# A change to a kernel

A Trainium2 kernel in raw Bass. Each change is traced through the code before it is run; then its result is given, and at the end why.

## The inputs

From the reference program:

~~~python
D_MODEL = 1024
BATCH = 1
SEQ = 256
DEPTH = 2
GRID_W = 64
CTX_LEN = 256
ROPE_BASE = 10000.0
EPS = 1e-6
N_MOD = 6
N_EVEN = (DEPTH + 1) // 2
N_ODD = DEPTH // 2
ATTN_BLK = 128
CONV_W = 4
CONV_PAD = (2, 1)
MLA_HEADS = 8
MLA_NOPE = 64
MLA_ROPE = 32
MLA_QK = MLA_NOPE + MLA_ROPE
MLA_V = 64
MLA_Q_RANK = 384
MLA_KV_RANK = 256
LRU_WIDTH = 512
LRU_BLOCKS = 8
LRU_BLOCK_DIM = LRU_WIDTH // LRU_BLOCKS
LRU_C = 8.0
AB_IN = MLA_Q_RANK + MLA_KV_RANK + MLA_ROPE + 2 * LRU_WIDTH
AB_OUT = MLA_HEADS * MLA_V + LRU_WIDTH
SWA_HEADS = 8
SWA_KV_HEADS = 2
SWA_HD = 64
WINDOW = 128
SSD_HEADS = 8
SSD_HD = 64
SSD_INNER = SSD_HEADS * SSD_HD
SSD_STATE = 128
SSD_GROUPS = 2
SSD_CHUNK = 128
SSD_CONV_DIM = SSD_INNER + 2 * SSD_GROUPS * SSD_STATE
CD_IN = SWA_HEADS * SWA_HD + 2 * SWA_KV_HEADS * SWA_HD + SSD_INNER + SSD_CONV_DIM + 2 * SSD_HEADS
CD_OUT = SWA_HEADS * SWA_HD + SSD_INNER
N_EXPERTS = 32
N_GROUPS = 4
EXPERTS_PER_GROUP = N_EXPERTS // N_GROUPS
TOP_K = 2
~~~

The reference program's inputs, by name, type and shape:

~~~text
x: float32 [1, 256, 1024]
c: float32 [1, 1024]
ctx: float32 [1, 256, 1024]
c_ctx: float32 [1024]
ada_w: float32 [2, 1024, 6144]
ada_b: float32 [2, 6144]
norm1_g: float32 [2, 1024]
norm2_g: float32 [2, 1024]
ab_w_in: float32 [1, 1024, 1696]
ab_w_out: float32 [1, 1024, 1024]
mla_q_norm_g: float32 [1, 384]
mla_w_q_up: float32 [1, 384, 768]
mla_kv_norm_g: float32 [1, 256]
mla_w_kv_up: float32 [1, 256, 1024]
mla_q_head_g: float32 [1, 96]
mla_k_head_g: float32 [1, 96]
lru_conv_w: float32 [1, 4, 512]
lru_conv_b: float32 [1, 512]
lru_w_a: float32 [1, 2, 8, 64, 64]
lru_b_a: float32 [1, 2, 512]
lru_w_x: float32 [1, 2, 8, 64, 64]
lru_b_x: float32 [1, 2, 512]
lru_lambda: float32 [1, 2, 512]
cd_w_in: float32 [1, 1024, 2320]
cd_w_out: float32 [1, 1024, 1024]
swa_q_head_g: float32 [1, 64]
swa_k_head_g: float32 [1, 64]
swa_sink: float32 [1, 8]
ssd_conv_w: float32 [1, 4, 1024]
ssd_conv_b: float32 [1, 1024]
ssd_a_log: float32 [1, 2, 8]
ssd_dt_bias: float32 [1, 2, 8]
ssd_d: float32 [1, 2, 8]
ssd_norm_g: float32 [1, 512]
router_w: float32 [1024, 32]
router_b: float32 [32]
moe_w_gate: float32 [2, 32, 1024, 512]
moe_w_up: float32 [2, 32, 1024, 512]
moe_w_down: float32 [2, 32, 512, 1024]
~~~

## The kernel

This version passes the check below. Parts that the changes do not touch are left out, as marked.

~~~python
import numpy as np
from contextlib import ExitStack
import concourse.bass as bass
from concourse import mybir
F32 = mybir.dt.float32
I32 = mybir.dt.int32
U32 = mybir.dt.uint32
ALU = mybir.AluOpType
ACT = mybir.ActivationFunctionType
AX = mybir.AxisListType
P = 128
D = 1024
KC = D // P
SEQ = 256
NT = 4
LT = SEQ // P
T = NT * P
NMOD = 6
EPS = 1e-6
BANK = 512
QR, KVR, RP = 384, 256, 32
NH, NOPE, QK, VD = 8, 64, 96, 64
# ... lines 23 to 27 left out
NE, NG, EPG, TOPK, DE = 32, 4, 8, 2, 512
MB = 32
MAXB = [(n * TOPK) // MB + NE for n in (2 * SEQ, SEQ)]
CB = P // MB
BIG = 1.0e30
class Chain:
    def __init__(self, engine, sem):
        self.engine, self.sem, self.n = engine, sem, 0
    def step(self, ins):
        self.n += 1
        ins.then_inc(self.sem, 1)
        self.engine.wait_ge(self.sem, self.n)
    def go(self, ins):
        self.n += 1
        ins.then_inc(self.sem, 1)
    def wait(self):
        self.engine.wait_ge(self.sem, self.n)
def cut(region, offset, *dims):
    n = int(np.prod(dims))
    flat = region[:, offset:offset + n]
    if len(dims) == 1:
        return flat
    names = "abcd"[:len(dims)]
    spec = f"p ({' '.join(names)}) -> p {' '.join(names)}"
    return flat.rearrange(spec, **{k: v for k, v in zip(names[1:], dims[1:])})
class Core:
    def __init__(self, nc, ctx, ins, outs):
        self.nc, self.ctx, self.i, self.o = nc, ctx, ins, outs
        self.n_sem, self.stage_sems = 0, []
        def sb(name, n, dt=F32, rows=P):
            return ctx.enter_context(nc.sbuf_tensor("sb_" + name, [rows, n], dt))
# ... lines 59 to 61 left out
        self.ht_flat = sb("ht", NT * D)
        self.scr = sb("scratch", 15360)
        self.x = cut(self.x_flat, 0, NT, D)
        self.h = cut(self.h_flat, 0, NT, D)
        self.ht = cut(self.ht_flat, 0, KC, T)
        self.ident = sb("ident", P)
        self.cols_ab = sb("cols_ab", 49)
        self.cols_cd = sb("cols_cd", 44)
        self.stat = sb("stat", 184)
        self.bound = sb("bound", 34, I32, 1)
        self.slot = sb("slot", 2 * NT, U32)
        self.wsel = sb("wsel", 2 * NT)
        self.ps = [ctx.enter_context(nc.psum_tensor(f"bank{b}", [P, BANK], F32)) for b in range(8)]
        self.mod = nc.dram_tensor("mod", [2, 2 * NMOD * D], F32).ap()
        self.sorted_out = nc.dram_tensor("sorted_out", [(MAXB[0] + 1) * MB, D], F32).ap()
# ... lines 77 to 88 left out
            def _(pool):
                self.nc.clear_and_free_semaphores(self.stage_sems)
        self.stage_sems = []
    def bank(self, b, *dims):
        return cut(self.ps[b], 0, *dims)
class Modulation:
# ... lines 95 to 102 left out
        self.bias = tables[:, 0:self.n * P]
# ... lines 104 to 107 left out
    def preset_tables(self, done):
        self.c.nc.gpsimd.memset(self.bias, 0.0).then_inc(done, 1)
        self.c.nc.gpsimd.memset(self.gain, 1.0).then_inc(done, 1)
    def spread_columns(self, done):
        step, v = self.c.dve_chain.step, self.c.nc.vector
# ... lines 113 to 116 left out
    def load_weights(self, engine, a, done):
        layer, ch = self.chunks[a]
# ... lines 119 to 122 left out
    def load_tables(self, engine, done):
        i, Q = self.c.i, self.Q
        for q in range(Q):
            at = 0
            for layer, lo, hi in self.segments:
                src = i["ada_b"][layer].rearrange("(ch q n) -> q ch n", q=Q, n=P)[q]
                engine.dma_start(self.rows_of(self.bias, q, at, at + hi - lo), src[lo:hi].partition_broadcast(2)).then_inc(done, 16)
                at += hi - lo
            for pair in range(len(self.scales) // 2):
                layer, ch = self.chunks[self.scales[2 * pair]]
# ... lines 133 to 141 left out
    def finish(self, a, bank, done):
        v = self.c.nc.vector
        part = self.bias[:, a * P:(a + 1) * P]
        last = v.tensor_tensor(part, self.c.ps[bank][:, 0:P], part, ALU.add)
# ... lines 146 to 150 left out
    def store(self, engine, done):
        for q in range(self.Q):
            at = 0
            for layer, lo, hi in self.segments:
                dst = self.c.mod[:, layer * NMOD * D:(layer + 1) * NMOD * D].rearrange("s (ch q n) -> q s ch n", q=self.Q, n=P)[q]
                engine.dma_start(dst[:, lo:hi], self.rows_of(self.bias, q, at, at + hi - lo)).then_inc(done, 16)
                at += hi - lo
def first_stage(c, md):
# ... lines 159 to 173 left out
    streams = [(c.ident[:], i["ident"]), (c.x[:, 0:LT, :], i["x"].rearrange("b (t p) d -> p (b t) d", p=P)),
# ... lines 175 to 179 left out
    with nc.Block() as block:
        @block.sync
        def _(sp):
            sp.dma_start(cond[:, 0, :], i["c"].rearrange("b (p k) -> p (b k)", k=KC)).then_inc(cond_in, 16)
            sp.dma_start(cond[:, 1, :], i["c_ctx"].rearrange("(p k) -> p k", k=KC)).then_inc(cond_in, 16)
            for a in range(md.n):
                if a >= len(md.ring):
                    sp.wait_ge(product, a - len(md.ring) + 1)
                md.load_weights(sp, a, w_in[a])
            sp.wait_ge(row_done, md.n)
            md.store(sp, stored)
            sp.wait_ge(stored, 16 * md.Q * len(md.segments))
        @block.gpsimd
        def _(pool):
            md.preset_tables(preset)
        @block.scalar
        def _(act):
            act.wait_ge(cond_in, 32)
            nc.scalar.activation(md.silu[:, :, :], cond[:, :, :], ACT.Silu).then_inc(cond_ready, 1)
            act.wait_ge(preset, 2)
            md.load_tables(act, tables_in)
            for dst, src in vectors + streams:
                act.dma_start(dst, src).then_inc(loaded, 16)
            act.wait_ge(tables_in, 16 * md.n_loads)
            act.wait_ge(loaded, n_setup)
        @block.tensor
        def _(pe):
            pe.wait_ge(columns, 1)
            for a in range(md.n):
                pe.wait_ge(w_in[a], 16)
                md.product(a, a).then_inc(product, 1)
            pe.wait_ge(loaded, n_setup)
            nc.tensor.transpose(c.ps[4][:, 0:49], ab, c.ident[0:49, 0:49])
            nc.tensor.transpose(c.ps[4][:, 64:108], cd, c.ident[0:44, 0:44]).then_inc(rows_t, 1)
        @block.vector
        def _(dve):
            dve.wait_ge(cond_ready, 1)
            md.spread_columns(columns)
            dve.wait_ge(tables_in, 16 * md.n_loads)
            for a in range(md.n):
                dve.wait_ge(product, a + 1)
                md.finish(a, a, row_done)
            dve.wait_ge(rows_t, 1)
            c.dve_chain.step(nc.vector.tensor_copy(c.cols_ab[:], c.ps[4][:, 0:49]))
            c.dve_chain.step(nc.vector.tensor_copy(c.cols_cd[:], c.ps[4][:, 64:108]))
def mod_row(c, stream, layer, slot, n=1):
    at = (layer * NMOD + slot) * D
    return c.mod[stream, at:at + n * D].partition_broadcast(P)
def norm_stage(c, layer, half, tiles, prefetch=None, at=0):
    nc = c.nc
    streams = sorted({t // LT for t in tiles})
    gs = [cut(c.scr, at + s * 2 * D, 2, D) for s in range(2)]
    ss = c.stat[:, 0:NT]
    n = len(tiles)
    mod_in, sums, mean, root, h_ready, turned, ht_ready = (
        c.sem(x) for x in ("mod_in", "square_sums", "mean_ready", "root_ready", "h_ready", "h_turned", "ht_ready"))
    with nc.Block() as block:
        @block.sync
        def _(sp):
            for s in streams:
                sp.dma_start(gs[s].rearrange("p a b -> p (a b)"), mod_row(c, s, layer, 3 * half, 2)).then_inc(mod_in, 16)
            if prefetch:
                prefetch(sp)
        @block.scalar
        def _(act):
            for t in tiles:
                nc.scalar.activation(c.h[:, t, :], c.x[:, t, :], ACT.Square, accum_out=ss[:, t:t + 1]).then_inc(sums, 1)
            act.wait_ge(mean, 1)
            nc.scalar.activation(ss[:, 0:n], ss[:, 0:n], ACT.Sqrt).then_inc(root, 1)
            for t in tiles:
                act.wait_ge(turned, t + 1)
                for q in range(2):
                    b = 2 * (t % 2) + q
                    last = nc.scalar.activation(c.ht[:, 4 * q:4 * q + 4, t * P:(t + 1) * P], c.bank(b, 4, P), ACT.Copy)
                    last.then_inc(ht_ready, 1)
        @block.vector
        def _(dve):
            dve.wait_ge(sums, n)
            nc.vector.tensor_scalar(ss[:, 0:n], ss[:, 0:n], 1.0 / D, EPS, ALU.mult, ALU.add).then_inc(mean, 1)
            dve.wait_ge(root, 1)
            c.dve_chain.step(nc.vector.reciprocal(ss[:, 0:n], ss[:, 0:n]))
            dve.wait_ge(mod_in, 16 * len(streams))
            for t in tiles:
                g = gs[t // LT]
                c.dve_chain.step(nc.vector.scalar_tensor_tensor(c.h[:, t, :], c.x[:, t, :], ss[:, t:t + 1], g[:, 1, :],
                                                                ALU.mult, ALU.mult))
                nc.vector.tensor_tensor(c.h[:, t, :], c.h[:, t, :], g[:, 0, :], ALU.add).then_inc(h_ready, 1)
        @block.tensor
        def _(pe):
            for t in tiles:
                pe.wait_ge(h_ready, t + 1)
                if t >= 2:
                    pe.wait_ge(ht_ready, 2 * (t - 1))
                for k in range(KC):
                    b = 2 * (t % 2) + k // 4
                    last = nc.tensor.transpose(c.bank(b, 4, P)[:, k % 4, :], c.h[:, t, k::KC], c.ident[:])
                last.then_inc(turned, 1)
def load_chunk(c, sp, w_dram, w_in, chunk_of, ch):
    c0, n = chunk_of[ch]
    sp.dma_start(cut(c.ring[1], (ch % 3) * KC * BANK, KC, n),
                 w_dram.rearrange("o (p k) n -> p (o k) n", k=KC)[:, :, c0:c0 + n]).then_inc(w_in[ch % 3], 16)
def softplus_head(c, x, e):
    nc, step = c.nc, c.dve_chain.step
# ... lines 283 to 285 left out
    nc, step = c.nc, c.dve_chain.step
# ... lines 287 to 300 left out
    nc, step = c.nc, c.dve_chain.step
# ... lines 302 to 309 left out
def head_norm(c, w, g, sq, ss, heads, width, mean_ready, root_ready, n):
    nc, step = c.nc, c.dve_chain.step
    step(nc.vector.tensor_tensor(sq, w, w, ALU.mult))
    step(nc.vector.tensor_reduce(ss, sq, AX.X, ALU.add))
    nc.vector.tensor_scalar(ss, ss, 1.0 / width, EPS, ALU.mult, ALU.add).then_inc(mean_ready, 1)
# ... lines 315 to 319 left out
    nc, step = c.nc, c.dve_chain.step
# ... lines 321 to 346 left out
        self.sp = [c.scr[:, 15272 + 8 * j:15280 + 8 * j] for j in range(3)]
# ... lines 348 to 361 left out
def project_lru_stage(c, m, w_in):
    nc, i = c.nc, c.i
    S = c.sem
# ... lines 365 to 376 left out
        S(x) for x in ("log_a_ready", "tanh_ready", "a_ready", "root_in_ready", "root_ready", "lru_gate_gelu"))
# ... lines 378 to 386 left out
    with nc.Block() as block:
        @block.sync
        def _(sp):
            sp.wait_ge(zeroed, 1)
            for d in range(2):
                for g, name in enumerate(("lru_w_a", "lru_w_x")):
                    for half in range(2):
                        src = i[name][0, d].rearrange("(j two) r q -> two r j q", two=2)[half]
                        sp.dma_start(m.wg[64 * half:64 * half + 64, d, g, :, 64 * half:64 * half + 64], src).then_inc(gates_in, 16)
            sp.wait_ge(product, 4)
            load_chunk(c, sp, i["ab_w_in"], w_in, CHUNKS_AB, 3)
            sp.dma_start(m.wq, i["mla_w_q_up"].rearrange("o (k p) n -> p (o k) n", p=P)).then_inc(up_in, 16)
            sp.dma_start(m.wkv, i["mla_w_kv_up"].rearrange("o (k p) n -> p (o k) n", p=P)).then_inc(up_in, 16)
        @block.gpsimd
        def _(pool):
            nc.gpsimd.memset(c.scr[:, 11168:11168 + 2048], 0.0).then_inc(zeroed, 1)
            zero_pads(c, m.xrp, 4)
            pool.sem_inc(pads, 1)
        @block.tensor
        def _(pe):
# ... lines 407 to 420 left out
            def gate(n):
# ... lines 422 to 424 left out
                nc.tensor.matmul(c.ps[4 + n % 4][:], m.wg[:, d, g, j, :], m.xc[:, j, :], start=True, stop=True).then_inc(gate_product, 1)
# ... lines 426 to 437 left out
        def _(act):
            def copy_out(u):
                act.wait_ge(product, u + 1)
                nc.scalar.activation(units[u][2], source(u), ACT.Copy).then_inc(out_a, 1)
# ... lines 442 to 445 left out
            for n in range(16):
# ... lines 447 to 449 left out
                nc.scalar.activation(m.lru[d][g][:, j, :], c.ps[4 + n % 4][:], ACT.Sigmoid, bias=cb[:, col:col + 1]).then_inc(gated, 1)
            for d in range(2):
                a, _, th, _, _ = m.lru[d]
                act.wait_ge(log_a, 4 * (d + 1))
                nc.scalar.activation(th[:, :, :], a[:, :, :], ACT.Tanh, scale=-1.0).then_inc(th_ready, 1)
# ... lines 455 to 458 left out
            for d in range(2):
                b = m.lru[d][3]
                act.wait_ge(root_in, d + 1)
                nc.scalar.activation(b[:, :, :], b[:, :, :], ACT.Sqrt).then_inc(rooted, 1)
# ... lines 463 to 467 left out
        def _(dve):
            step, go, v = c.dve_chain.step, c.dve_chain.go, nc.vector
# ... lines 470 to 483 left out
            def scan(d):
# ... lines 485 to 488 left out
                for stream in (1, 0):
# ... lines 490 to 494 left out
                    c.dve_chain.wait()
# ... lines 496 to 528 left out
def mla_stage(c, m, md):
    nc, i = c.nc, c.i
    S = c.sem
    lat_sum, lat_mean, lat_root, lat_norm, lat_turned, cq_t, ckv_t = (
        S(x) for x in ("latent_sums", "latent_mean", "latent_root", "latent_normed", "latent_turned", "cq_turned_copied", "ckv_turned_copied"))
    up, up_out, mean_r, root_r, head_ready, head_turned, head_copied = (
        S(x) for x in ("up_product", "up_copied", "head_mean", "head_root", "head_ready", "head_turned", "head_t_copied"))
# ... lines 536 to 540 left out
    ss = c.stat[:, 8:16]
    rows = [w.rearrange("p (h f) -> p h f", h=NH) for w in m.work]
# ... lines 543 to 549 left out
    with nc.Block() as block:
# ... lines 551 to 563 left out
        def _(pool):
            md.preset_tables(preset)
            pool.wait_ge(preset, 2)
            md.load_tables(pool, tables_in)
# ... lines 568 to 614 left out
        def _(act):
            for t in range(NT):
                c.act_chain.step(nc.scalar.activation(m.junk, m.tm[:, t, 0:QR], ACT.Square, accum_out=lat[:, t:t + 1]))
                c.act_chain.step(nc.scalar.activation(m.junk[:, 0:KVR], m.tm[:, t, QR:QR + KVR], ACT.Square,
                                                      accum_out=lat[:, NT + t:NT + t + 1]))
            act.sem_inc(lat_sum, 1)
            act.wait_ge(lat_mean, 1)
            nc.scalar.activation(lat, lat, ACT.Sqrt).then_inc(lat_root, 1)
            for t in range(NT):
                act.wait_ge(lat_turned, t + 1)
                nc.scalar.activation(m.cqt[:, :, t * P:(t + 1) * P], c.bank(4 - 2 * (t % 2), 4, P)[:, 0:QR // P, :], ACT.Copy).then_inc(cq_t, 1)
# ... lines 626 to 640 left out
            def root(n):
                act.wait_ge(mean_r, n + 1)
                nc.scalar.activation(ss, ss, ACT.Sqrt).then_inc(root_r, 1)
# ... lines 644 to 659 left out
        def _(dve):
# ... lines 661 to 670 left out
            for t in range(NT):
                dve.wait_ge(lat_turned, t + 1)
                v.tensor_copy(m.ckvt[:, :, t * P:(t + 1) * P], c.bank(5 - 2 * (t % 2), 4, P)[:, 0:KVR // P, :]).then_inc(ckv_t, 1)
# ... lines 674 to 690 left out
def attention_stage(c, units, qt, kt, v_of, scale, dst_t, p, pt, width, sink=None, mask=None, sp_work=None, md=None):
    nc = c.nc
    n = len(units)
    scored, masked, nmax_r, exp_r, p_ready, turned, pt_ready, product, out_r = (
        c.sem(x) for x in ("scored", "masked", "negative_max", "exp_done", "probs_ready", "probs_turned", "probs_t_copied", "pv_product", "attn_copied"))
# ... lines 696 to 705 left out
    with nc.Block() as block:
# ... lines 707 to 724 left out
        def _(pool):
            if md:
                md.preset_tables(preset)
                pool.wait_ge(preset, 2)
                md.load_tables(pool, tables_in)
        @block.tensor
        def _(pe):
            def score(u):
# ... lines 733 to 735 left out
                nc.tensor.matmul(c.ps[u % 3][:, k0 * P:T], qt[0:width, h, t * P:(t + 1) * P], kt(h)[0:width, k0 * P:T],
                                 start=True, stop=True).then_inc(scored, 1)
# ... lines 738 to 748 left out
            for u in range(n):
# ... lines 750 to 756 left out
                last.then_inc(turned, 1)
# ... lines 758 to 769 left out
        def _(act):
            def exponential(u):
# ... lines 772 to 774 left out
                if u >= 3:
                    act.wait_ge(turned, u - 2)
                nc.scalar.activation(p[:, s, k0 * P:T], c.ps[s][:, k0 * P:T], ACT.Exp, bias=nm[s], scale=scale,
                                     accum_out=rs[s]).then_inc(exp_r, 1)
                if sink is not None:
                    nc.scalar.activation(es[s], nm[s], ACT.Exp, bias=sink[:, h:h + 1]).then_inc(den_r, 1)
            exponential(0)
            exponential(1)
            for u in range(n):
                act.wait_ge(turned, u + 1)
# ... lines 785 to 787 left out
                nc.scalar.activation(pt[:, u % 2, k0:NT, :], c.bank(3 + u % 2, 4, P)[:, k0:NT, :], ACT.Copy).then_inc(pt_ready, 1)
# ... lines 789 to 791 left out
        def _(dve):
            step = c.dve_chain.step
            def maximum(u):
                h, t, k0 = units[u]
                dve.wait_ge(scored, u + 1)
# ... lines 797 to 812 left out
            def copy_out(u):
# ... lines 814 to 816 left out
                nc.vector.tensor_copy(dst_t[r, h // 2, t * P:(t + 1) * P], c.ps[5 + u % 2][r, 0:P]).then_inc(out_r, 1)
# ... lines 818 to 821 left out
            for u in range(n):
                k0 = units[u][2]
                dve.wait_ge(exp_r, u + 1)
                den = rs[u % 3]
# ... lines 826 to 829 left out
                nc.vector.tensor_scalar(p[:, u % 3, k0 * P:T], p[:, u % 3, k0 * P:T], den, None, ALU.mult).then_inc(p_ready, 1)
# ... lines 831 to 840 left out
def output_stage(c, layer, tiles, wo, halves, free, sp_work=None, pool_work=None):
# ... lines 842 to 844 left out
    tmp = c.scr[:, free + 2 * D:free + 2 * D + BANK]
    streams = sorted({t // LT for t in tiles})
    units = [(t, q) for t in tiles for q in range(2)]
    with nc.Block() as block:
        @block.sync
        def _(sp):
            for s in streams:
                sp.dma_start(gates[s], mod_row(c, s, layer, 2)).then_inc(gate_in, 16)
            if sp_work:
                sp_work(sp)
        if pool_work:
            @block.gpsimd
            def _(pool):
                pool_work(pool)
        @block.tensor
        def _(pe):
            for u, (t, q) in enumerate(units):
                if u >= 4:
                    pe.wait_ge(taken, u - 3)
                for k in range(KC):
                    src = halves[k // 4][:, k % 4, t * P:(t + 1) * P]
                    last = nc.tensor.matmul(c.ps[u % 4][:], src, wo[:, k, q * BANK:(q + 1) * BANK], start=k == 0, stop=k == KC - 1)
                last.then_inc(product, 1)
        @block.vector
        def _(dve):
            dve.wait_ge(gate_in, 16 * len(streams))
            for u, (t, q) in enumerate(units):
                dve.wait_ge(product, u + 1)
                cols = slice(q * BANK, (q + 1) * BANK)
                c.dve_chain.step(nc.vector.tensor_tensor(tmp, c.ps[u % 4][:], gates[t // LT][:, cols], ALU.mult))
                c.dve_chain.step(nc.vector.tensor_tensor(c.x[:, t, cols], c.x[:, t, cols], tmp, ALU.add))
                dve.sem_inc(taken, 1)
RING = 3
YB = 4
class MoE:
    def __init__(self, c, layer):
        self.layer = layer
        self.nt = nt = NT if layer == 0 else LT
        self.small_in = c.sem("router_in")
        self.gu_in = [c.sem(f"gate_up_in{j}") for j in range(RING)]
        self.down_in = [c.sem(f"down_in{j}") for j in range(RING)]
        slots = (c.ring[0], c.ring[1], c.scr[:, 3072:])
        self.gu = [cut(s, 0, 2, KC, DE) for s in slots]
        self.down = [cut(s, 2 * KC * DE, DE // P, D) for s in slots]
        self.rw = cut(c.scr, 0, KC, NE)
        self.rb = c.scr[:, 256:288]
        self.count = c.scr[:, 288:320]
        self.before = cut(c.scr, 320, 2, P)
        o = 576
        n = NT * NE
        self.sc, self.bi, self.oh0, self.oh1, self.oh, self.rank, self.tmp = (cut(c.scr, o + j * n, NT, NE) for j in range(7))
        o += 7 * n
        self.top = cut(c.scr, o, NT, NG, 8)
        self.gs = cut(c.scr, o + 128, NT, 8)
        self.best = cut(c.scr, o + 160, NT, 8)
# ... lines 900 to 908 stand in the diff
        self.xt = cut(c.scr, 576, KC, MB)
        self.sg = c.scr[:, 832:832 + P]
        self.hm = c.scr[:, 960:960 + P]
        self.hmt = cut(c.scr, 1088, DE // P, MB)
# ... lines 913 to 956 stand in the diff
                for g in range(NG):
                    go(v.max(m.top[:, t, g, :], m.bi[:, t, g * EPG:(g + 1) * EPG]))
            wait()
            step(v.tensor_tensor(m.gs[:, 0:nt, 0:NG], m.top[:, 0:nt, :, 0], m.top[:, 0:nt, :, 1], ALU.add))
            for t in range(nt):
                go(v.max(m.best[:, t, :], m.gs[:, t, :]))
            wait()
            for t in range(nt):
                go(v.max_index(m.which[:, t, :], m.best[:, t, :], m.gs[:, t, :]))
            wait()
            step(v.tensor_copy(m.gsel[:, 0:nt, 0:1], m.which[:, 0:nt, 0:1]))
# ... lines 968 to 977 stand in the diff
            for t in range(nt):
# ... lines 979 to 1012 stand in the diff
        dst, src, done = m.down[j], c.i[name].rearrange("l e (p k) n -> l p e (k n)", k=DE // P), m.down_in[j]
    else:
        dst, src, done = m.gu[j][:, int(name == "moe_w_up")], c.i[name].rearrange("l e (p k) n -> l p e (k n)", k=KC), m.gu_in[j]
    sp.dma_start(dst.rearrange("p k n -> p (k n)"), src[m.layer][:, at, :].rearrange("p e n -> p (e n)")).then_inc(done, 16)
def load_gate_up(c, m, sp, e, j):
    load_matrix(c, m, sp, e, j, "moe_w_gate")
    load_matrix(c, m, sp, e, j, "moe_w_up")
def load_expert(c, m, sp, e, j):
    load_gate_up(c, m, sp, e, j)
    load_matrix(c, m, sp, e, j, "moe_w_down")
def load_router(c, m, sp):
    sp.dma_start(m.rw, c.i["router_w"].rearrange("(p k) e -> p k e", k=KC)).then_inc(m.small_in, 16)
    sp.dma_start(m.rb, c.i["router_b"].partition_broadcast(P)).then_inc(m.small_in, 16)
    sp.dma_start(m.count, c.i["count"]).then_inc(m.small_in, 16)
    sp.dma_start(m.before, c.i["before"].rearrange("p (a b) -> p a b", a=2)).then_inc(m.small_in, 16)
def experts_stage(c, m):
    nc, nt = c.nc, m.nt
    S = c.sem
    gathered, xt_ready, gu_product, silu_r, hm_ready, hmt_ready, y_product, y_copied = (
        S(x) for x in ("rows_gathered", "rows_turned", "gate_up_product", "silu_ready", "hidden_ready", "hidden_turned",
                       "down_product", "block_out_copied"))
    rest_stored = S("last_blocks_stored")
    y_stored = [S(f"block_out_stored{j}") for j in range(YB)]
    hits, picked, moved_on = S("slot_hits"), S("rows_picked"), S("slots_moved_on")
    all_stored, released = S("all_blocks_stored"), S("slot_part_free")
    last_block = MAXB[m.layer]
    FQ, DQ = DE // CB, D // CB
    ROUNDS = NE // RING
    def bound(engine, e, low, high):
        at = slice(e, e + 1) if isinstance(e, int) else bass.ds(e, 1)
        return engine.value_load(c.bound[0:1, at], min_val=low, max_val=high)
    def total(engine):
        return bound(engine, NE, NE, last_block)
    with nc.Block() as block:
        @block.sync
        def _(sp):
            def refill(e, j):
                end = bound(sp, e - (RING - 1), 1, last_block)
                sp.wait_ge(gu_product, end)
                sp.sem_inc(released, 1)
                load_gate_up(c, m, sp, e, j)
# ... lines 1054 to 1060 stand in the diff
            for e in range(ROUNDS * RING, NE):
                refill(e, e % RING)
        @block.tensor
        def _(pe):
            def gather():
                for t in range(nt):
                    for q in range(CB):
                        last = nc.tensor.matmul(c.ps[0][MB * q:MB * q + MB, 0:DQ], m.pick[:, t, :], c.h[:, t, q * DQ:(q + 1) * DQ],
                                                start=t == 0, stop=t == nt - 1)
                last.then_inc(gathered, 1)
            def expert(e, j, rounds):
                first = bound(pe, e, 0, last_block - 1)
                end = bound(pe, e + 1, 1, last_block)
                with pe.Fori(first, end) as b:
                    pe.wait_ge(m.gu_in[j], rounds * 32 + 32)
                    pe.wait_ge(xt_ready, b + 1)
                    for k in range(KC):
                        for q in range(CB):
                            last = nc.tensor.matmul(c.bank(1, 2, FQ)[MB * q:MB * q + MB, :, :], m.xt[:, k, :],
                                                    m.gu[j][:, :, k, q * FQ:(q + 1) * FQ], start=k == 0, stop=k == KC - 1)
# ... lines 1081 to 1099 left out
        def _(act):
# ... lines 1101 to 1104 left out
            def block_out(b, j, stored, times):
                act.wait_ge(gu_product, b + 1)
                nc.scalar.activation(m.sg, c.ps[1][:, 0:FQ], ACT.Silu).then_inc(silu_r, 1)
# ... lines 1108 to 1113 left out
                act.dma_start(c.sorted_out[bass.ds(b * MB, MB), :], m.yb[j]).then_inc(stored, 16)
# ... lines 1115 to 1129 left out
        def _(dve):
            v = nc.vector
            def pick(n):
                v.tensor_tensor(m.hit, m.count.unsqueeze(1).unsqueeze(1).to_broadcast([P, 2, nt, MB]),
                                m.cur.unsqueeze(3).to_broadcast([P, 2, nt, MB]), ALU.is_equal).then_inc(hits, 1)
                dve.wait_ge(hits, n + 1)
                v.tensor_tensor(m.pick, m.hit[:, 0], m.hit[:, 1], ALU.add).then_inc(picked, 1)
                v.tensor_scalar(m.cur, m.cur, float(-MB), None, ALU.add).then_inc(moved_on, 1)
                dve.wait_ge(moved_on, n + 1)
            def turn_rows():
                v.transpose(m.xt, c.bank(0, MB, KC).rearrange("p j k -> p k j")).then_inc(xt_ready, 1)
# ... lines 1141 to 1144 left out
            with dve.Fori(0, total(dve)) as b:
                dve.wait_ge(silu_r, b + 1)
                v.tensor_tensor(m.hm, m.sg, c.ps[1][:, FQ:2 * FQ], ALU.mult).then_inc(hm_ready, 1)
# ... lines 1148 to 1152 left out
def combine_stage(c, m, layer, tiles, out=None):
    nc = c.nc
    gate_in, gathered, added = c.sem("moe_gate_in"), [c.sem(f"rows_gathered{t}") for t in tiles], c.sem("rows_added")
    stored = c.sem("out_stored")
    streams = sorted({t // LT for t in tiles})
    with nc.Block() as block:
        @block.sync
        def _(sp):
            for s in streams:
                sp.dma_start(m.gate[:, s, :], mod_row(c, s, layer, 5)).then_inc(gate_in, 16)
            if out is not None:
                for t in tiles:
                    sp.wait_ge(added, t + 1)
                    sp.dma_start(out[0, t * P:(t + 1) * P, :], c.x[:, t, :]).then_inc(stored, 16)
                sp.wait_ge(stored, 16 * len(tiles))
        @block.gpsimd
        def _(pool):
            for t in tiles:
                for k in range(TOPK):
                    pool.indirect_dma_start(m.pair[:, t, k, :], None, c.sorted_out,
                                            bass.IndirectOffsetOnAxis(ap=c.slot[:, k * NT + t:k * NT + t + 1], axis=0)
                                            ).then_inc(gathered[t], 16)
        @block.vector
        def _(dve):
            step = c.dve_chain.step
            dve.wait_ge(gate_in, 16 * len(streams))
            for t in tiles:
                dve.wait_ge(gathered[t], 32)
                y0, y1 = m.pair[:, t, 0, :], m.pair[:, t, 1, :]
                step(nc.vector.tensor_scalar(y0, y0, c.wsel[:, t:t + 1], None, ALU.mult))
                step(nc.vector.scalar_tensor_tensor(y0, y1, c.wsel[:, NT + t:NT + t + 1], y0, ALU.mult, ALU.add))
# ... lines 1184 to 1194 stand in the diff
SH = 8
SI = SH * HD
SWA = NH * HD
class MixerCD:
    def __init__(self, c):
        self.q = cut(c.scr, 0, LT, SWA)
        self.kv = cut(c.scr, 1024, NT, 2 * KVH * HD)
        self.z = cut(c.scr, 2048, LT, SI)
        self.dt = cut(c.scr, 3072, NT, 2 * SH)
        self.xbp = cut(c.scr, 3200, 8, 2, SEQ + 4)
        self.qt = cut(c.scr, 7360, NH, SEQ)
        self.kt = cut(c.scr, 9408, KVH, T)
        self.y_t = cut(c.scr, 10432, 4, SEQ)
        self.tri = cut(c.scr, 11456, 4, 2 * P)
        self.y = cut(c.scr, 12480, LT, SI)
        o = 13504
        self.qg, self.kg = c.scr[:, o:o + HD], c.scr[:, o + HD:o + 2 * HD]
        self.rope_flat = c.scr[:, o + 128:o + 256]
        self.rope = cut(c.scr, o + 128, 2, LT, 2, HD // 4)
        self.sink = c.scr[:, o + 256:o + 264]
        self.alog, self.bias = c.scr[:, o + 272:o + 288], c.scr[:, o + 288:o + 304]
# ... lines 1216 to 1220 left out
        self.sp = [cut(c.scr, o + 128 + 64 * j, NT, 2 * SH) for j in range(3)]
# ... lines 1222 to 1232 left out
def project_ssd_stage(c, m, w_in):
    nc, i = c.nc, c.i
    S = c.sem
# ... lines 1236 to 1245 left out
        S(x) for x in ("xs_turned", "xs_copied", "cumulated", "cb_product", "cb_masked", "row_broadcast", "exponent_ready", "decay_ready",
                       "mixer_ready", "head_done", "y_done"))
    y_mean, y_root, y_normed, y_turned, yt_copied, y_sq = (
        S(x) for x in ("y_mean", "y_root", "y_normed", "y_turned", "y_t_copied", "y_squares"))
    ss = c.stat[:, 8:10]
# ... lines 1251 to 1261 left out
    with nc.Block() as block:
        @block.sync
        def _(sp):
            sp.dma_start(m.bias, i["ssd_dt_bias"].rearrange("o d h -> o (d h)")[0].partition_broadcast(P)).then_inc(steps_in, 16)
# ... lines 1266 to 1277 left out
        def _(pool):
            zero_pads(c, m.xbp, 8)
            pool.sem_inc(pads, 1)
        @block.tensor
        def _(pe):
# ... lines 1283 to 1364 left out
            pe.wait_ge(y_normed, LT)
# ... lines 1366 to 1370 left out
        def _(act):
# ... lines 1372 to 1378 left out
            def copy_input(s):
                act.wait_ge(xs_turned, s + 1)
                nc.scalar.activation(m.xs[:, s, :], c.ps[6 + s % 2][:], ACT.Copy).then_inc(xs_copied, 1)
# ... lines 1382 to 1401 left out
            for t in lat_tiles:
                act.wait_ge(y_done, t + 1)
                nc.scalar.activation(m.work[:, t, :], m.y[:, t, :], ACT.Square, accum_out=ss[:, t:t + 1]).then_inc(y_sq, 1)
            act.wait_ge(y_mean, 1)
            nc.scalar.activation(ss, ss, ACT.Sqrt).then_inc(y_root, 1)
            for t in lat_tiles:
                act.wait_ge(y_turned, t + 1)
                nc.scalar.activation(m.y_t[:, :, t * P:(t + 1) * P], c.bank(1 + t, 4, P), ACT.Copy).then_inc(yt_copied, 1)
        @block.vector
        def _(dve):
            step, v = c.dve_chain.step, nc.vector
            for u in range(NT):
                dve.wait_ge(product, u + 1)
                v.tensor_copy(units[u][2], c.ps[bank_of(u)][:, 0:2 * SH]).then_inc(out_v, 1)
# ... lines 1416 to 1448 left out
            c.dve_chain.wait()
# ... lines 1450 to 1475 left out
            dve.wait_ge(y_sq, LT)
            v.tensor_scalar(ss, ss, 1.0 / SI, EPS, ALU.mult, ALU.add).then_inc(y_mean, 1)
            dve.wait_ge(y_root, 1)
            step(v.reciprocal(ss, ss))
            for t in lat_tiles:
                v.scalar_tensor_tensor(m.y[:, t, :], m.y[:, t, :], ss[:, t:t + 1], m.ng, ALU.mult, ALU.mult).then_inc(y_normed, 1)
def swa_heads_stage(c, m, sp_work):
    nc = c.nc
    S = c.sem
    mean_r, root_r, ready, turned, copied = (S(x) for x in ("head_mean", "head_root", "head_ready", "head_turned", "head_t_copied"))
# ... lines 1486 to 1488 left out
    ss = c.stat[:, 16:16 + first[-1]]
# ... lines 1490 to 1492 left out
    with nc.Block() as block:
        @block.sync
        def _(sp):
            sp_work(sp)
        @block.tensor
        def _(pe):
            for n, (w, _, _, heads, _, _) in enumerate(units):
                pe.wait_ge(ready, n + 1)
                if n >= 2:
                    pe.wait_ge(copied, n - 1)
                for h in range(heads):
                    b = 2 * (n % 2) + h // 4
                    last = nc.tensor.transpose(c.bank(b, 4, P)[0:HD, h % 4, :], w[:, h * HD:(h + 1) * HD], c.ident[:])
                last.then_inc(turned, 1)
        @block.scalar
        def _(act):
            act.wait_ge(mean_r, 1)
            nc.scalar.activation(ss, ss, ACT.Sqrt).then_inc(root_r, 1)
            for n, (_, _, _, heads, dst, t) in enumerate(units):
                act.wait_ge(turned, n + 1)
                for q in range((heads + 3) // 4):
                    k = min(4, heads)
                    last = nc.scalar.activation(dst[0:HD, 4 * q:4 * q + k, t * P:(t + 1) * P], c.bank(2 * (n % 2) + q, 4, P)[0:HD, 0:k, :], ACT.Copy)
                    c.act_chain.step(last)
                act.sem_inc(copied, 1)
        @block.vector
        def _(dve):
# ... lines 1520 to 1525 left out
            v.tensor_scalar(ss, ss, 1.0 / HD, EPS, ALU.mult, ALU.add).then_inc(mean_r, 1)
# ... lines 1527 to 1536 left out
def program(nc, ins, outs):
    with ExitStack() as ctx:
# ... lines 1539 to 1542 left out
        last = Modulation(c, [(1, 6, Modulation.CH)], [(c.ring[0], j * KC * BANK) for j in range(3)],
                          c.ring[1][:, 8192:9216], c.ring[1][:, 9216:10240])
# ... lines 1545 to 1558 left out
        def clear_spare_blocks(pool):
            none, rows = c.h_flat[:, 3072:3072 + D], c.sorted_out.shape[0]
# ... lines 1561 to 1598 left out
def shape_constants():
# ... lines 1600 to 1614 left out
    count = np.broadcast_to(np.arange(NE, dtype=f), (P, NE))
# ... lines 1616 to 1619 left out
def kernel(**inputs):
# ... lines 1621 to 1625 left out
    ins = {k[3:]: nc.dram_tensor(k, v.shape, mybir.dt.from_np(v.dtype), kind="ExternalInput").ap() for k, v in arrays.items()}
# ... lines 1627 to 1629 left out
~~~

## The check

Each version is built for the chip and then run in the instruction-level simulator with its race detector on. The run must end, and the outputs must be finite and agree with the reference within bounds. A version can fail by a data race, a semaphore race, a deadlock, NaN or inf, wrong values, a read of memory that it has not written, or a refusal by the build. The simulator fills memory that was never written with NaN and refuses most reads of bytes that still belong to an earlier tile.

## Change 1, to the kernel above

~~~diff
--- before.py
+++ after.py
@@ -900,9 +900,20 @@
         self.which = c.scr[:, o + 192:o + 224].bitcast(U32).rearrange("p (t e) -> p t e", e=8)
         self.gsel = cut(c.scr, o + 224, NT, 2)
         self.gmask = cut(c.scr, o + 232, NT, NG)
-        self.ssel = cut(c.scr, o + 248, 2, NT)
+        self.ssel = cut(c.scr, o + 248, 2, NT)[:, :, 0:nt]
         self.cnt, self.nb, self.incl, self.zero = (c.scr[:, o + 264 + 32 * j:o + 296 + 32 * j] for j in range(4))
-        self.den = c.scr[:, o + 392:o + 396]
+        self.den = c.scr[:, o + 392:o + 392 + nt]
+        self.diag = cut(c.scr, 576, NT, P)
+        self.chosen = cut(c.scr, 576 + 2 * n, 2, NT, NE)[:, :, 0:nt, :]
+        self.oh_and_none = cut(c.scr, 576 + 4 * n, nt + 1, NE)
+        self.modcol = cut(c.scr, 1868, 2, 2, KC)
+        self.stack = c.scr[:, 1900:1932]
+        self.steps = c.scr[:, 1932:1932 + nt * P // MB]
+        self.eps = c.scr[:, 1948:1949]
+        self.part = c.scr[:, 2448:2448 + T]
+        self.pairs = cut(c.scr, 2448, 2, nt, NE)
+        self.over = cut(c.scr, 2448, NE, nt * P // MB)
+        self.rows = [cut(c.scr, 15360 - 4 * D + s * 2 * D, 2, D) for s in range(2)]
         self.cur = cut(c.scr, 2048, 2, nt)
         self.hit = cut(c.scr, 2064, 2, nt, MB)
         self.pick = cut(c.scr, 2320, nt, MB)
@@ -913,44 +924,111 @@
         self.yb = [c.ht_flat[0:MB, j * D:(j + 1) * D] for j in range(YB)]
         self.pair = cut(c.scr, 4096, NT, 2, D)
         self.gate = cut(c.scr, 0, 2, D)
-def route_stage(c, m, layer, tiles, sp_work):
-    nc = c.nc
-    nt = len(tiles)
+def front_stage(c, m, tiles):
+    nc, nt = c.nc, m.nt
     S = c.sem
-    logits, scored, chosen, ranked = (S(x) for x in ("router_logits", "router_scores", "experts_chosen", "ranks"))
-    oh = (m.oh0, m.oh1)
+    cols_in, rows_in, eps_set, means, roots, scaled, turned, ht_ready, h_ready = (
+        S(x) for x in ("mod_columns_in", "mod_rows_in", "eps_set", "square_means", "roots_ready", "roots_spread", "x_turned", "ht_ready", "h_ready"))
+    part_logits, part_copied, logits, scored, chosen, ranked, stacked = (
+        S(x) for x in ("part_logits", "part_copied", "router_logits", "router_scores", "experts_chosen", "ranks", "ident_stacked"))
+    streams = range(nt // LT)
+    ss = c.stat[:, 0:NT]
+    W = LT * P
     def spread(ap, n):
         return ap.unsqueeze(len(ap.shape)).to_broadcast([*ap.shape, n])
     with nc.Block() as block:
         @block.sync
         def _(sp):
-            sp_work(sp)
+            at = (m.layer * NMOD + 3) * D
+            for s in streams:
+                sp.dma_start(m.modcol[:, s], c.mod[s, at:at + 2 * D].rearrange("(a p k) -> p a k", a=2, k=KC)).then_inc(cols_in, 16)
+            load_router(c, m, sp)
+            for s in streams:
+                sp.dma_start(m.rows[s].rearrange("p a b -> p (a b)"), mod_row(c, s, m.layer, 3, 2)).then_inc(rows_in, 16)
+            load_expert(c, m, sp, 1, 1)
+            load_gate_up(c, m, sp, 2, 2)
+            sp.wait_ge(h_ready, nt)
+            load_matrix(c, m, sp, 2, 2, "moe_w_down")
+        @block.scalar
+        def _(act):
+            for s in streams:
+                for t in range(s * LT, (s + 1) * LT):
+                    nc.scalar.activation(c.h[:, t, :], c.x[:, t, :], ACT.Square, scale=D ** -0.5, accum_out=ss[:, t:t + 1]).then_inc(means, 1)
+                if s == 0:
+                    act.wait_ge(eps_set, 1)
+                act.wait_ge(means, (s + 1) * LT)
+                of_stream = ss[:, s * LT:(s + 1) * LT]
+                nc.scalar.activation(of_stream, of_stream, ACT.Sqrt, bias=m.eps).then_inc(roots, 1)
+            act.wait_ge(cols_in, 16 * len(streams))
+            for s in streams:
+                for b in range(4):
+                    act.wait_ge(turned, 4 * s + b + 1)
+                    for k in (2 * b, 2 * b + 1):
+                        last = nc.scalar.activation(c.ht[:, k, s * W:(s + 1) * W], c.bank(4 + b, 2, W)[:, k % 2, :], ACT.Identity,
+                                                    bias=m.modcol[:, s, 0, k:k + 1], scale=m.modcol[:, s, 1, k:k + 1])
+                    last.then_inc(ht_ready, 1)
+            for s in streams:
+                act.wait_ge(part_logits, s + 1)
+                nc.scalar.activation(m.part[:, s * W:(s + 1) * W], c.ps[3 * s][:, 0:W], ACT.Copy).then_inc(part_copied, 1)
+            act.wait_ge(logits, 1)
+            nc.scalar.activation(m.sc[:, 0:nt, :], c.bank(1, 16, NE)[:, 0:nt, :], ACT.Sigmoid).then_inc(scored, 1)
         @block.tensor
         def _(pe):
+            for s in streams:
+                for b in range(4):
+                    if s > 0:
+                        pe.wait_ge(ht_ready, 4 * (s - 1) + b + 1)
+                    for t in range(s * LT, (s + 1) * LT):
+                        pe.wait_ge(scaled, t + 1)
+                        for k in (2 * b, 2 * b + 1):
+                            last = nc.tensor.matmul(c.bank(4 + b, 2, LT, P)[:, k % 2, t % LT, :], c.x[:, t, k::KC], m.diag[:, t, :],
+                                                    start=True, stop=True)
+                    last.then_inc(turned, 1)
             pe.wait_ge(m.small_in, 64)
+            for s in streams:
+                pe.wait_ge(ht_ready, 4 * s + 4)
+                for i in range(KC // CB):
+                    for q in range(CB):
+                        k = q * (KC // CB) + i
+                        last = nc.tensor.matmul(c.ps[3 * s][MB * q:MB * q + MB, 0:W], m.rw[:, k, :], c.ht[:, k, s * W:(s + 1) * W],
+                                                start=i == 0, stop=i == KC // CB - 1)
+                last.then_inc(part_logits, 1)
+            pe.wait_ge(stacked, 1)
+            for s in streams:
+                pe.wait_ge(part_copied, s + 1)
+                for t in range(s * LT, (s + 1) * LT):
+                    last = nc.tensor.matmul(c.bank(1, 16, NE)[:, t, :], m.part[:, t * P:(t + 1) * P], m.stack, start=True, stop=True)
+            last.then_inc(logits, 1)
+            rank, prior, every = c.bank(2, 16, NE), m.before[:, 0, :], m.before[:, 1, :]
+            pe.wait_ge(chosen, 1)
+            nc.tensor.matmul(rank[:, 0:nt + 1, :], prior, m.oh_and_none, start=True, stop=False)
             for t in range(nt):
-                for k in range(KC):
-                    last = nc.tensor.matmul(c.bank(0, 16, NE)[:, t, :], c.ht[:, k, t * P:(t + 1) * P], m.rw[:, k, :],
-                                            start=k == 0, stop=k == KC - 1)
-            last.then_inc(logits, 1)
-            pe.wait_ge(chosen, 1)
-            for t in range(nt):
-                for s in range(t + 1):
-                    nc.tensor.matmul(c.bank(1, 16, NE)[:, t, :], m.before[:, int(s < t), :], m.oh[:, s, :],
-                                     start=s == 0, stop=s == t)
-            for s in range(nt):
-                last = nc.tensor.matmul(c.bank(1, 16, NE)[:, nt, :], m.before[:, 1, :], m.oh[:, s, :], start=s == 0, stop=s == nt - 1)
+                last = nc.tensor.matmul(rank[:, t + 1:nt + 1, :], every, m.oh[:, t:t + 1, :].to_broadcast([P, nt - t, NE]),
+                                        start=False, stop=t == nt - 1)
             last.then_inc(ranked, 1)
-        @block.scalar
-        def _(act):
-            act.wait_ge(logits, 1)
-            nc.scalar.activation(m.sc[:, 0:nt, :], c.bank(0, 16, NE)[:, 0:nt, :], ACT.Sigmoid).then_inc(scored, 1)
         @block.vector
         def _(dve):
             step, go, wait, v = c.dve_chain.step, c.dve_chain.go, c.dve_chain.wait, nc.vector
-            step(v.memset(m.gs[:, :, :], -BIG))
-            step(v.memset(m.zero, 0.0))
+            v.memset(m.eps, EPS).then_inc(eps_set, 1)
+            v.tensor_reduce(m.stack, c.ident[:].rearrange("p (q e) -> p e q", e=MB), AX.X, ALU.add).then_inc(stacked, 1)
+            for s in streams:
+                of_stream = ss[:, s * LT:(s + 1) * LT]
+                dve.wait_ge(roots, s + 1)
+                step(v.reciprocal(of_stream, of_stream))
+                for t in range(s * LT, (s + 1) * LT):
+                    v.tensor_scalar(m.diag[:, t, :], c.ident[:], ss[:, t:t + 1], None, ALU.mult).then_inc(scaled, 1)
+            dve.wait_ge(rows_in, 16 * len(streams))
+            for t in tiles:
+                g = m.rows[t // LT]
+                step(v.scalar_tensor_tensor(c.h[:, t, :], c.x[:, t, :], ss[:, t:t + 1], g[:, 1, :], ALU.mult, ALU.mult))
+                v.tensor_tensor(c.h[:, t, :], c.h[:, t, :], g[:, 0, :], ALU.add).then_inc(h_ready, 1)
             dve.wait_ge(m.small_in, 64)
+            go(v.memset(m.gs[:, :, :], -BIG))
+            go(v.memset(m.zero, 0.0))
+            go(v.memset(m.oh_and_none[:, nt, :], 0.0))
+            go(v.tensor_scalar(m.steps, m.count[:, 0:nt * P // MB], float(MB), None, ALU.mult))
+            wait()
+            step(v.memset(m.steps[:, 0:1], -1.0))
             dve.wait_ge(scored, 1)
             step(v.tensor_tensor(m.bi[:, 0:nt, :], m.sc[:, 0:nt, :], m.rb.unsqueeze(1).to_broadcast([P, nt, NE]), ALU.add))
             for t in range(nt):
@@ -968,10 +1046,8 @@
             step(v.tensor_tensor(m.gmask[:, 0:nt, :], m.count[:, 0:NG].unsqueeze(1).to_broadcast([P, nt, NG]),
                                  m.gsel[:, 0:nt, 0:1].to_broadcast([P, nt, NG]), ALU.is_equal))
             step(v.tensor_scalar(m.gmask[:, 0:nt, :], m.gmask[:, 0:nt, :], -1.0, BIG, ALU.add, ALU.mult))
-            for t in range(nt):
-                go(v.tensor_tensor(m.bi[:, t, :].rearrange("p (g e) -> p g e", g=NG), m.bi[:, t, :].rearrange("p (g e) -> p g e", g=NG),
-                                   spread(m.gmask[:, t, :], EPG), ALU.add))
-            wait()
+            by_group = m.bi[:, 0:nt, :].rearrange("p t (g e) -> p t g e", g=NG)
+            step(v.tensor_tensor(by_group, by_group, spread(m.gmask[:, 0:nt, :], EPG), ALU.add))
             for t in range(nt):
                 go(v.max(m.best[:, t, :], m.bi[:, t, :]))
             wait()
@@ -979,34 +1055,30 @@
                 go(v.max_index(m.which[:, t, :], m.best[:, t, :], m.bi[:, t, :]))
             wait()
             step(v.tensor_copy(m.gsel[:, 0:nt, :], m.which[:, 0:nt, 0:2]))
-            for k in range(TOPK):
-                go(v.tensor_tensor(oh[k][:, 0:nt, :], m.count.unsqueeze(1).to_broadcast([P, nt, NE]),
-                                     m.gsel[:, 0:nt, k:k + 1].to_broadcast([P, nt, NE]), ALU.is_equal))
-            wait()
-            v.tensor_tensor(m.oh[:, 0:nt, :], m.oh0[:, 0:nt, :], m.oh1[:, 0:nt, :], ALU.add).then_inc(chosen, 1)
-            for k in range(TOPK):
-                step(v.tensor_tensor(m.tmp[:, 0:nt, :], oh[k][:, 0:nt, :], m.sc[:, 0:nt, :], ALU.mult))
-                step(v.tensor_reduce(m.ssel[:, k, 0:nt], m.tmp[:, 0:nt, :], AX.X, ALU.add))
-            step(v.tensor_tensor(m.den[:, 0:nt], m.ssel[:, 0, 0:nt], m.ssel[:, 1, 0:nt], ALU.add))
-            step(v.reciprocal(m.den[:, 0:nt], m.den[:, 0:nt]))
-            for k in range(TOPK):
-                step(v.tensor_tensor(c.wsel[:, k * NT:k * NT + nt], m.ssel[:, k, 0:nt], m.den[:, 0:nt], ALU.mult))
+            step(v.tensor_tensor(m.chosen, m.count.unsqueeze(1).unsqueeze(1).to_broadcast([P, TOPK, nt, NE]),
+                                 spread(m.gsel[:, 0:nt, :].rearrange("p t k -> p k t"), NE), ALU.is_equal))
+            v.tensor_tensor(m.oh[:, 0:nt, :], m.chosen[:, 0], m.chosen[:, 1], ALU.add).then_inc(chosen, 1)
+            step(v.tensor_tensor(m.pairs, m.chosen, m.sc[:, 0:nt, :].unsqueeze(1).to_broadcast([P, TOPK, nt, NE]), ALU.mult))
+            step(v.tensor_reduce(m.ssel, m.pairs, AX.X, ALU.add))
+            step(v.tensor_tensor(m.den, m.ssel[:, 0, :], m.ssel[:, 1, :], ALU.add))
+            step(v.reciprocal(m.den, m.den))
+            step(v.tensor_tensor(c.wsel[:].rearrange("p (k t) -> p k t", k=TOPK)[:, :, 0:nt], m.ssel,
+                                 m.den.unsqueeze(1).to_broadcast([P, TOPK, nt]), ALU.mult))
+            rank = c.bank(2, 16, NE)
             dve.wait_ge(ranked, 1)
-            step(v.tensor_copy(m.cnt, c.bank(1, 16, NE)[:, nt, :]))
-            step(v.tensor_scalar(m.nb, m.cnt, float(MB), 1.0, ALU.is_gt, ALU.add))
-            for j in range(2, nt * P // MB):
-                step(v.scalar_tensor_tensor(m.nb, m.cnt, float(MB * j), m.nb, ALU.is_gt, ALU.add))
+            step(v.tensor_copy(m.cnt, rank[:, nt, :]))
+            step(v.tensor_tensor(m.over, spread(m.cnt, nt * P // MB), m.steps.unsqueeze(1).to_broadcast([P, NE, nt * P // MB]), ALU.is_gt))
+            step(v.tensor_reduce(m.nb, m.over, AX.X, ALU.add))
             step(v.tensor_tensor_scan(m.incl, m.nb, m.zero, 0.0, ALU.add, ALU.add))
-            step(v.tensor_copy(c.bound[0:1, 0:1], m.zero[0:1, 0:1]))
-            step(v.tensor_copy(c.bound[0:1, 1:NE + 1], m.incl[0:1, :]))
-            step(v.tensor_scalar(c.bound[0:1, NE + 1:NE + 2], m.incl[0:1, NE - 1:NE], -1.0, None, ALU.add))
+            go(v.tensor_copy(c.bound[0:1, 0:1], m.zero[0:1, 0:1]))
+            go(v.tensor_copy(c.bound[0:1, 1:NE + 1], m.incl[0:1, :]))
+            go(v.tensor_scalar(c.bound[0:1, NE + 1:NE + 2], m.incl[0:1, NE - 1:NE], -1.0, None, ALU.add))
             step(v.tensor_tensor(m.nb, m.incl, m.nb, ALU.subtract))
             step(v.scalar_tensor_tensor(m.rank[:, 0:nt, :], m.nb.unsqueeze(1).to_broadcast([P, nt, NE]), float(MB),
-                                        c.bank(1, 16, NE)[:, 0:nt, :], ALU.mult, ALU.add))
-            for k in range(TOPK):
-                step(v.tensor_tensor(m.tmp[:, 0:nt, :], oh[k][:, 0:nt, :], m.rank[:, 0:nt, :], ALU.mult))
-                step(v.tensor_reduce(m.cur[:, k, :], m.tmp[:, 0:nt, :], AX.X, ALU.add))
-                step(v.tensor_copy(c.slot[:, k * NT:k * NT + nt], m.cur[:, k, :]))
+                                        rank[:, 0:nt, :], ALU.mult, ALU.add))
+            step(v.tensor_tensor(m.pairs, m.chosen, m.rank[:, 0:nt, :].unsqueeze(1).to_broadcast([P, TOPK, nt, NE]), ALU.mult))
+            step(v.tensor_reduce(m.cur, m.pairs, AX.X, ALU.add))
+            step(v.tensor_copy(c.slot[:].rearrange("p (k t) -> p k t", k=TOPK)[:, :, 0:nt], m.cur))
 def load_matrix(c, m, sp, e, j, name):
     at = slice(e, e + 1) if isinstance(e, int) else bass.ds(e, 1)
     if name == "moe_w_down":
@@ -1054,7 +1126,6 @@
                 sp.wait_ge(y_product, end)
                 sp.sem_inc(released, 1)
                 load_matrix(c, m, sp, e, j, "moe_w_down")
-            load_matrix(c, m, sp, 2, 2, "moe_w_down")
             with sp.Fori(1, ROUNDS) as r:
                 for j in range(RING):
                     refill(r * RING + j, j)
@@ -1184,11 +1255,7 @@
                 step(nc.vector.tensor_tensor(y0, y0, m.gate[:, t // LT, :], ALU.mult))
                 nc.vector.tensor_tensor(c.x[:, t, :], c.x[:, t, :], y0, ALU.add).then_inc(added, 1)
 def moe(c, m, tiles, out=None):
-    def ahead(sp):
-        load_router(c, m, sp)
-        load_expert(c, m, sp, 1, 1)
-    norm_stage(c, m.layer, 1, tiles, ahead, at=15360 - 4 * D)
-    route_stage(c, m, m.layer, tiles, lambda sp: load_gate_up(c, m, sp, 2, 2))
+    front_stage(c, m, tiles)
     experts_stage(c, m)
     combine_stage(c, m, m.layer, tiles, out)
 CHUNKS_CD = [(2304, 16), (1280, 512), (1792, 512), (0, 512), (512, 256), (768, 512)]
~~~

### Trace

1. The diff, hunk by hunk.
- `MoE.__init__`: `ssel` and `den` are narrowed. New scratch views are `diag`, `chosen`, `oh_and_none`, `modcol`, `stack`, `steps`, `eps`, `part`, `pairs`, `over` and `rows`.
- `front_stage` replaces `norm_stage` plus `route_stage`. It has 16 semaphores and uses banks 0 to 7.
- Group masking becomes one 4-D op instead of a loop.
- Selection, counting and slots use `chosen`, `pairs`, `over` and bank 2.
- `experts_stage` loses the load of down matrix 2, which moves behind `h_ready`.
- `moe` calls `front_stage`.

2. Scratch map, with n = 128 and o = 1472. `sc` is 576–704, `bi` 704–832, `oh` 1088–1216, `rank` 1216–1344, `top` 1472–1600, `ssel` 1720–1728, `zero` 1832–1864, `den` 1864–1868. New: `modcol` 1868–1900, `stack` 1900–1932, `steps` up to 1948, `eps` 1948, `part` and `over` 2448–2960, `pairs` 2448–2704. `pick` ends at 2320+128 = 2448 and slot 2 starts at 3072. The intended aliases are `diag` 576–1088 over `sc`, `bi` and `chosen` (832–1088), `oh_and_none` 1088–1248 over the first 32 of `rank`, and `rows` 11264–15360 over down slot 2.

3. Does an alias get overwritten early? `diag` is last read by the transposing matmuls. `sc` is written after `act.wait_ge(logits, 1)`, which PE increments later in its queue, and `bi` and `chosen` follow `scored`. The `none` row is read by the first rank matmul, while `m.rank` is written after `dve.wait_ge(ranked, 1)`. `pairs` follows `scored`, so PE has finished with `part`. `over` and the second `pairs` lie on the DVE chain, each user stepped. All of these are ordered.

4. Down matrix 2 lands on `rows`. `sp.wait_ge(h_ready, nt)` needs all nt adds, and each preceding multiply was stepped, so every read of `rows` is over. Gate/up 2 fills 3072–11264, which no operand of this stage touches. `down_in[2]` still receives one load, so the later waits keep their counts.

5. Statistics. `scale=D ** -0.5` is 1/32, so the accumulated sum is the mean square. ACT waits `means` 2, then takes Sqrt with bias `eps` after `eps_set`; stream 1 waits `means` 4. Layer 1 runs only s = 0 with nt = 2. DVE waits `roots` s+1 and steps the reciprocal before `diag` reads `ss`. Accumulators of tiles 2 and 3 are other columns. DVE's write of `c.h` comes after `roots`, which ACT raises after waiting for that stream's squares, so the squares left in `c.h` are ordered too.

6. Turning x. The product of `c.x[:, t, k::KC]` with `m.diag[:, t, :]` gives [feature 8p+k, token], scaled by 1/rms. `modcol` is read with "(a p k) -> p a k", so partition p, column k holds element 8p+k of slot 3 (a = 0, shift) and slot 4 (a = 1, scale). Identity uses a = 0 as bias and a = 1 as scale, matching `g[:, 0]` added and `g[:, 1]` multiplied. Each matmul has start and stop; the Trainium skill's PSUM page says a first matmul clears bits and not data, so the four blocks of a bank survive one another.

7. Bank reuse. PE (s=0, b=0..3) raises `turned` to 4. For (1,0) it waits `ht_ready` 1, for (1,3) it waits 4. ACT raises `ht_ready` to 4s+b+1 after both reads of bank 4+b. Can one increment cover two activations? The increment sits on the second (k = 2b+1); the first has none. The skill's PSUM page gives ScalarE's queue as strict FIFO and says engine-attached updates fire on completion. FIFO issue is not literally completion order, but the second activation runs behind the first through the same pipe. This stays the least firmly closed point: the printed passing code on ACT increments every activation, although on PE it lets one increment cover many.

8. Cycle check. ACT does both streams' squares and roots before it waits for `turned`. DVE makes all four `diag` tiles before waiting `rows_in`. PE's first wait is `scaled` 1. SP issues every load before its single `h_ready` wait, and `h_ready` needs only `roots`, `rows_in` and DVE. `cols_in` and `small_in` are issued first. No wait depends on itself.

9. Logits. The q-th group of 32 output partitions accumulates k = 2q and 2q+1 in bank 3s, columns 0–256, with start on i = 0. Quadrants are independent zero regions, so four open groups in one bank do not clear one another. ACT copies bank 0 while PE may write bank 3, and PE then writes bank 1, so no bank is shared at one time. `stack[p, e]` is 1 where p mod 32 = e, so `part.T @ stack` sums the four quarters for [token, expert]. `stacked` is waited before its use, and `part` is fully written on 128 partitions.

10. Ranks in bank 2. The first matmul writes nt+1 blocks of `prior`, zero for the `none` row. Then t = 0 adds `every` of tile 0 to blocks 1 to 4, t = 1 to blocks 2 to 4, and t = 3 to block 4. Block t gains all earlier tiles and block nt the totals, as before. The first write set the bits of all these columns, so the rest accumulate. A repeated moving block is a zero step in the free dimension.

11. Block counts. `steps` becomes 0, 32, …, 480 with entry 0 overwritten by -1 after `wait()`. The count of `cnt > steps` is 1 plus the number of j in 1..15 with cnt above 32j, which is the old sum. For nt = 2 there are 8 entries, the same as the old range.

12. Shapes. `chosen`, `pairs` and `by_group` have three free dims, as `m.hit` already does. `ssel` is [P,2,nt] against a reduce of [P,2,nt,NE]. `wsel` and `slot` views are [P,2,4] cut to nt, placing k at k·NT as before. `gs`, `zero` and `none` memsets use `go` and are followed by `wait()` before any reader. The three `bound` writes are collected by the next `step`. PSUM operands are one per DVE instruction, and none goes to GpSimd.

13. Left out: semaphore creation and clearing, and the stage before `moe`. Nothing printed shows the earlier gate/up load meeting an unfinished transfer there.

14. Weighing. No fault was found. The riskiest new access is PE's read of `c.ht[:, 2b]`, covered only by the increment on the following activation, and the closing line is `pe.wait_ge(ht_ready, 4 * s + 4)` together with ScalarE's in-order queue. The forecast is a pass; if it fails, a race reported there is likeliest.

Verdict before the run: it passes the check (chance of passing: 77 in 100).

### Result

The version passed the check. It also gave the right result on a Trainium2 chip.

## Why change 1 passed

A near version failed with a data race:

~~~text
PsumBankConflict: PSUM bank conflict (core 0): PE WRITE(bank0) and the earlier Activation READ(bank0) both use PSUM bank 0, partitions 0-31, and nothing orders them: the earlier instruction is Activation instruction #215 and engine PE is only synchronized with Activation instructions through #214.
Prior Instruction I-3440 : ACT Activation wait:S[part_logits_112]>=1 out=[dt.float32@sb_scratch_set+2448:[[15360, 128], [1, 256]]] in=[dt.float32@bank0_set:[[512, 128], [1, 256]], 0, 1, 0] func=ActivationFunctionType.Copy  update:S[part_copied_113]++1
[cut]
~~~

From that version to this one (the hunks that bear on the fault; 3 others are left out):

~~~diff
--- before.py
+++ after.py
@@ -969,5 +970,5 @@
             for s in streams:
                 act.wait_ge(part_logits, s + 1)
-                nc.scalar.activation(m.part[:, s * W:(s + 1) * W], c.ps[0][:, s * W:(s + 1) * W], ACT.Copy).then_inc(part_copied, 1)
+                nc.scalar.activation(m.part[:, s * W:(s + 1) * W], c.ps[3 * s][:, 0:W], ACT.Copy).then_inc(part_copied, 1)
             act.wait_ge(logits, 1)
             nc.scalar.activation(m.sc[:, 0:nt, :], c.bank(1, 16, NE)[:, 0:nt, :], ACT.Sigmoid).then_inc(scored, 1)
@@ -990,5 +991,5 @@
                     for q in range(CB):
                         k = q * (KC // CB) + i
-                        last = nc.tensor.matmul(c.ps[0][MB * q:MB * q + MB, s * W:(s + 1) * W], m.rw[:, k, :], c.ht[:, k, s * W:(s + 1) * W],
+                        last = nc.tensor.matmul(c.ps[3 * s][MB * q:MB * q + MB, 0:W], m.rw[:, k, :], c.ht[:, k, s * W:(s + 1) * W],
                                                 start=i == 0, stop=i == KC // CB - 1)
                 last.then_inc(part_logits, 1)
~~~

The most fragile place is the partial-logit product. PE computes stream 1's partials straight after stream 0's, and nothing between them waits for ACT's copy of stream 0: PE's waits there are `ht_ready` and, only after both streams, `part_copied`. The order is therefore carried by bank choice alone: `c.ps[3 * s]` puts stream 0 in bank 0 and stream 1 in bank 3, and ACT reads `c.ps[3 * s][:, 0:W]`. The stage uses bank 1 for logits, bank 2 for ranks and banks 4 to 7 for the turned tiles, so bank 3 is free.

The near version put both streams in `c.ps[0]` at columns `s * W:(s + 1) * W`. Its message names ACT instruction I-3440, the Copy of 256 columns from the start of bank 0 into scratch 2448, which is stream 0's copy, and a PE write to bank 0 that nothing orders. The PE instruction is cut; it is likely a stream 1 matmul with `q` = 0, given partitions 0-31.

The deciding rule is the Trainium skill's PSUM page and the message agrees: two engines on one bank and 32-partition quadrant collide even at disjoint columns. The page gives that as a hardware error, so the near version would likely be harmed on a chip too (not run).

The trace in hindsight. The forecast was right. Step 9 decided it: "ACT copies bank 0 while PE may write bank 3", so stream 1's matmuls never meet stream 0's copy. Step 8 is false in "SP issues every load before its single `h_ready` wait": `load_matrix(c, m, sp, 2, 2, "moe_w_down")` comes after it, as step 4 had said; no cycle follows, since nothing in the stage waits for that load. Step 14 named the `ht_ready` increment as the riskiest access, while the near run broke at the bank split. The pass shows the checker accepts one increment for two ACT activations. Step 13 left the semaphore set-up and the earlier stage open as unprinted; the pass shows no fault there.

To carry over. When a change lets PE produce a second partial result while ACT still copies the first, check that the two sit in different PSUM banks or different 32-partition quadrants, or that a wait separates them; disjoint columns of one bank and quadrant do not suffice.
